# A change to a kernel

A Trainium2 kernel in raw Bass for eight cores. Each change is traced through the code before it is run; then its result is given, and at the end why.

## The inputs

From the reference program:

~~~python
D_MODEL = 1024
BATCH = 4
SEQ = 4096
DEPTH = 2
DEC_BATCH = 32
DEC_SEQ = 32
PAST_LEN = 4096
CHUNK = 64
N_MIXERS = 2
N_ATTN_LAYERS = (DEPTH + 1) // 2
N_GMLP_LAYERS = DEPTH // 2
HEAD_DIM = 64
N_HEADS = D_MODEL // HEAD_DIM
N_KV_HEADS = 4
GQA_GROUP = N_HEADS // N_KV_HEADS
WINDOW = 128
WIN_CHUNKS = WINDOW // CHUNK
QKV_DIM = (N_HEADS + 2 * N_KV_HEADS) * HEAD_DIM
GMLP_CHUNK = 128
GMLP_HALF = 3 * D_MODEL
GMLP_GROUPS = 8
GMLP_GROUP_DIM = GMLP_HALF // GMLP_GROUPS
D_FF = 4 * D_MODEL
PLE_DIM = 256
EPS = 1e-6
NEG_INF = -1e30
kernel_name = 'hybrid_swa_sink_gmlp_stream_step'
def setup_inputs(seed: int = 0) -> dict:
    key = jax.random.key(seed)
    ks = jax.random.split(key, 24)
    f32 = jnp.float32
    nrm = lambda k, shape, scale: jax.random.normal(k, shape, f32) * scale
    win_rows = min(WINDOW, PAST_LEN)
    return {
        'x_prompt': nrm(ks[0], (BATCH, SEQ, D_MODEL), 1.0),
        'x_sample': nrm(ks[1], (DEC_BATCH, DEC_SEQ, D_MODEL), 1.0),
        'p_prompt': nrm(ks[2], (DEPTH, BATCH, SEQ, PLE_DIM), 1.0),
        'p_sample': nrm(ks[3], (DEPTH, DEC_BATCH, DEC_SEQ, PLE_DIM), 1.0),
        'cache_k': nrm(ks[4], (N_ATTN_LAYERS, DEC_BATCH, win_rows, N_KV_HEADS, HEAD_DIM), 1.0),
        'cache_v': nrm(ks[5], (N_ATTN_LAYERS, DEC_BATCH, win_rows, N_KV_HEADS, HEAD_DIM), 1.0),
        'g_mix': 1.0 + nrm(ks[6], (DEPTH, D_MODEL), 0.05),
        'g_ffn': 1.0 + nrm(ks[7], (DEPTH, D_MODEL), 0.05),
        'g_ple': 1.0 + nrm(ks[8], (DEPTH, D_MODEL), 0.05),
        'attn_w_qkv': nrm(ks[9], (N_ATTN_LAYERS, D_MODEL, QKV_DIM), D_MODEL ** -0.5),
        'attn_q_norm': 1.0 + nrm(ks[10], (N_ATTN_LAYERS, HEAD_DIM), 0.05),
        'attn_k_norm': 1.0 + nrm(ks[11], (N_ATTN_LAYERS, HEAD_DIM), 0.05),
        'attn_sinks': nrm(ks[12], (N_ATTN_LAYERS, N_HEADS), 1.0),
        'attn_w_o': nrm(ks[13], (N_ATTN_LAYERS, N_HEADS * HEAD_DIM, D_MODEL), (N_HEADS * HEAD_DIM) ** -0.5),
        'gmlp_w_uv': nrm(ks[14], (N_GMLP_LAYERS, D_MODEL, 2 * GMLP_HALF), D_MODEL ** -0.5),
        'gmlp_v_norm': 1.0 + nrm(ks[15], (N_GMLP_LAYERS, GMLP_HALF), 0.05),
        'gmlp_w_s': nrm(ks[16], (N_GMLP_LAYERS, GMLP_GROUPS, GMLP_CHUNK, GMLP_CHUNK), 0.5 * GMLP_CHUNK ** -0.5),
        'gmlp_b_s': 1.0 + nrm(ks[17], (N_GMLP_LAYERS, GMLP_GROUPS, GMLP_CHUNK), 0.02),
        'gmlp_w_out': nrm(ks[18], (N_GMLP_LAYERS, GMLP_HALF, D_MODEL), GMLP_HALF ** -0.5),
        'ffn_w1': nrm(ks[19], (DEPTH, D_MODEL, D_FF), D_MODEL ** -0.5),
        'ffn_w2': nrm(ks[20], (DEPTH, D_FF, D_MODEL), D_FF ** -0.5),
        'ple_w_proj': nrm(ks[21], (DEPTH, PLE_DIM, D_MODEL), PLE_DIM ** -0.5),
        'ple_w_gate': nrm(ks[22], (DEPTH, D_MODEL, D_MODEL), D_MODEL ** -0.5),
    }
~~~

## The kernel

This version passes the check below. Parts that the changes do not touch are left out, as marked.

~~~python
from contextlib import ExitStack
import numpy as np
import concourse.bass as bass
import concourse.mybir as mybir
from concourse.bass_utils import run_bass_kernel_spmd
F32 = mybir.dt.float32
BF16 = mybir.dt.bfloat16
AF = mybir.ActivationFunctionType
ALU = mybir.AluOpType
AX = mybir.AxisListType
EPS = 1e-6
N_HEADS = 16
SLOPES = [2.0 ** (-8.0 * (h + 1) / N_HEADS) for h in range(N_HEADS)]
NEG = -32768.0
NST = 2
TPS = 8
TP = TPS * 128
TMAX = TP + 128
NTOK = NST * TP + 128
NWB = 6
SLOT = 4096
AW = 73728 // 2
CN_G = 0
CN_QK = 48
CN_QS = 50
CN_SINK = 58
CN_VG = 74
CN_N = 98
GCOL = {"n0": 0, "nh": 0, "gn": 8, "fn0": 16, "fn1": 24, "pn0": 32, "pn1": 40}
def groups_of(st):
    return [(0, 512), (512, 512)] + ([(TP, 128)] if st == NST - 1 else [])
def tiles_of(t0, n):
    return range(t0 // 128, (t0 + n) // 128)
def by_chunk(ph, gi):
    return ph in ("gn", "n0", "nh")
def pooled(ph, gi):
    return ph == "nh" or ph == "n0" and gi != 0
def norm_tail(st, ph, gi, lag=0):
    out = [[] for _ in range(lag)] + [([] if by_chunk(ph, gi) else [("nm", st, ph, gi)]) + [("rs", st, ph, gi)]]
    if not ph.startswith("fn"):
        out += [[("ap", st, ph, gi, c), ("ap", st, ph, gi, c + 1)] for c in range(0, 8, 2)]
    return out
def unslot(slots):
    return [s for slot in slots for s in slot]
def pairwise(x, y):
    n = max(len(x), len(y))
    return [(x[i] if i < len(x) else []) + (y[i] if i < len(y) else []) for i in range(n)]
def merged(*parts):
    live = [[list(p), float(t), 0.0] for p, t in parts]
    out = []
    while live:
        s = min(live, key=lambda x: x[2] / x[1])
        if not s[0]:
            live.remove(s)
            continue
        steps, cost = s[0].pop(0)
        s[2] += cost
        out += steps
    return out
def flat(bundles):
    return [s for steps, _ in bundles for s in steps]
def small(gi):
    return gi in ("h", 2)
def head_job(kind, st, gi, c):
    return (kind, st, gi, c // 4 * 4 if small(gi) else c)
def qkv_bundles(st, gi, n, halo=False):
    out, wait = [], []
    if small(gi):
        jobs = [("kp", st, gi, 0)] + ([] if halo else [("qp", st, gi, 0), ("qp", st, gi, 4)])
        for j in jobs:
            out.append(([j + (0,)] + wait, 2048))
            out.append(([j + (1,)], 2048))
            wait = [("hb",) + j]
            if j[0] == "kp":
                out.append(([("vp", st, gi, 0 if halo else TPS)] + wait, 2048))
                wait = []
        return out + [([], 1024), (wait, 0)]
    lag = 2 if gi == 0 else 1
    for c in [("kp", st, gi, p) for p in range(2)]:
        out.append(([c + (0,), c + (1,)], 8 * n))
        wait.append(("hb",) + c)
    for t in tiles_of(*groups_of(st)[gi]):
        out.append(([("vp", st, gi, t)] + wait[:1], 8 * 256))
        wait = wait[1:]
    for q in [("qp", st, gi, c) for c in range(8)]:
        due = len(wait) - lag + 1
        out.append(([q + (0,)] + wait[:max(due, 0)] + [q + (1,)], 8 * n))
        wait = wait[max(due, 0):] + [("hb",) + q]
    out += [([w], 512) for w in wait]
    return out
def pooled_norm(st, ph, gi):
    out = [[("psq", st, ph, gi, c)] for c in range(2)]
    out += [[("nm", st, ph, gi, c)] + ([("psq", st, ph, gi, c + 2)] if c < 6 else []) for c in range(8)]
    return out + norm_tail(st, ph, gi)
def doubled(slots):
    return [slots[i] + (slots[i + 1] if i + 1 < len(slots) else []) for i in range(0, len(slots), 2)]
def threaded(bundles, slots, first):
    out = []
    for i, (steps, cost) in enumerate(bundles):
        j = i - first
        out.append((steps + (slots[j] if 0 <= j < len(slots) else []), cost))
    return out + [(x, 512) for x in slots[max(0, len(bundles) - first):]]
def attn_bundles(st, tiles):
    units = [(t, g) for t in tiles for g in range(4)]
    out = []
    for i in range(len(units) + 3):
        if i < len(units):
            for half in range(2):
                out.append(([("sc", st) + units[i] + (half,)], 1024))
        if 2 <= i < len(units) + 2:
            out.append(([("pv", st) + units[i - 2]], 1024))
        if i >= 3 and units[i - 3][1] == 3:
            out.append(([("tr", st, units[i - 3][0])], 1024))
    return out
def sample_bundles(st):
    out = []
    for g in range(4):
        out += [([("ss", st, g, kt)], 1024) for kt in range(2)]
        if g:
            out.append(([("spv", st, g - 1)], 1300))
    out += [([], 1024), ([("spv", st, 3)], 1300), ([], 1024), ([("tr", st, TPS)], 1024)]
    return out
def wo_bundles(st, gi, n, wait=()):
    out = []
    for dc in range(8):
        out.append(([("wo", st, gi, dc, 0)], 4 * max(n, 128)))
        steps = [("wo", st, gi, dc, 1), ("cp", st, "fn0", gi, dc), ("sq", st, "fn0", gi, dc)]
        if dc == 1:
            steps += wait
        out.append((steps, 4 * max(n, 128)))
    return out, unslot(norm_tail(st, "fn0", gi))
def blocks8(kind, st, tag, ph, ng):
    seq = [(dc, gi) for dc in range(6) for gi in range(ng)] + [(dc, gi) for gi in range(ng) for dc in (6, 7)]
    out, wait = [], []
    for dc, gi in seq:
        out.append((kind, st) + tag + (dc, gi))
        out += wait
        if kind == "wx":
            out.append(("cp", st, ph, gi, dc))
        out.append(("sq", st, ph, gi, dc))
        wait = unslot(norm_tail(st, ph, gi)) if dc == 7 and gi == 0 else []
    return out, [norm_tail(st, ph, gi, gi if ng == 3 else 1) for gi in range(1, ng)]
def ffn_steps(st, l, wait):
    ng = len(groups_of(st))
    out = []
    for f in range(32):
        for gi in range(ng):
            out.append(("w1", st, l, f, gi))
            out += wait.pop(0) if wait else []
    more, tails = blocks8("w2", st, (l,), "pn%d" % l, ng)
    return out + more, tails
def ple_bundles(st, l, gi, n, wait):
# ... lines 153 to 163 left out
    if l == 1:
        return out, []
    tail = norm_tail(st, "gn", gi)
    return out, [[("sq", st, "gn", gi, 7)], [("nm", st, "gn", gi, 6)], [("nm", st, "gn", gi, 7)] + tail[0]] + tail[1:]
def gate_bundles(st, l, tails):
    grp = groups_of(st)
    out, wait = [], tails[0]
    late = []
    if len(tails) > 1:
        wait, late = pairwise(wait, tails[1][:3]), tails[1][3:]
    for gi in range(len(grp)):
        bundles, wait = ple_bundles(st, l, gi, grp[gi][1], pairwise(wait, late) if gi == 1 else wait)
        out += [list(steps) for steps, _ in bundles]
    return out, wait
def rv_tiles(s):
    return [TPS] if s[2] == 2 else list(range(TPS))
def gmlp_steps(st, wait):
    grp = groups_of(st)
    ng = len(grp)
    out = []
    for gi in range(ng):
        for j in range(2):
            for t in tiles_of(*grp[gi]):
                out.append(("vv", st, gi, j, t))
                out += wait.pop(0) if wait else []
    order = [2, 0, 1] if ng == 3 else [0, 1]
    for j in range(2, 8):
        for gi in order:
            out += [("vv", st, gi, j, t) for t in tiles_of(*grp[gi])]
            if j == 7 and gi == 2:
                out.append(("rv", st, gi))
    queue = []
    for g in range(8):
        for j in range(3):
            for gi in range(ng):
                out.append(("uu", st, g, j, gi))
                if (g, j, gi) == (0, 0, 1):
                    out.append(("rv", st, 0))
                queue.append(("sp", st, g, j, gi))
                if len(queue) > 6:
                    out.append(queue.pop(0))
    out += queue
    more, tails = blocks8("wx", st, (), "fn1", ng)
    return out + more, unslot_pairs(tails)
def unslot_pairs(tails):
    wait = []
    for t in tails:
        wait = pairwise(wait, t)
    return wait
def stage_order(st):
    last = st == NST - 1
    grp = groups_of(st)
    ng = len(grp)
    out = [("begin", st)]
    if st == 0:
        out.append(("clear", 0))
        for c in range(8):
            out += [("sq", 0, "n0", 0, c), ("nm", 0, "n0", 0, c)]
        out += unslot(norm_tail(0, "n0", 0))
        out += flat(threaded(qkv_bundles(0, 0, 512), doubled(pooled_norm(0, "nh", "h")), 9))
        out += flat(qkv_bundles(0, "h", 128, halo=True))
        rest = [(slot, 1600) for slot in pooled_norm(0, "n0", 1)]
    else:
        qkv = threaded(qkv_bundles(st, 0, 512), doubled(pooled_norm(st, "n0", 2)), 0)
        out += flat(threaded(qkv, pooled_norm(st, "n0", 1), 4))
        rest = []
    rest += qkv_bundles(st, 1, 512)
    out += merged((attn_bundles(st, range(0, 4)), 58000), (rest, 74000 if st else 92000))
    wo, wait = wo_bundles(st, 0, 512)
    if last:
        wo = qkv_bundles(st, 2, 128) + wo
    out += merged((attn_bundles(st, range(4, 8)), 58000), (wo, 45000 if last else 33000))
    wo, wait = wo_bundles(st, 1, 512, wait)
    if not last:
        out.append(("halo", st))
        out += flat(wo)
    else:
        out += merged((sample_bundles(st), 18000), (wo, 33000))
        wo, wait = wo_bundles(st, 2, 128, wait)
        out += flat(wo)
    steps, tails = ffn_steps(st, 0, [[], wait])
    out += steps
    gates, wait = gate_bundles(st, 0, tails)
    out += unslot(gates)
    steps, wait = gmlp_steps(st, wait)
    out += steps
    steps, tails = ffn_steps(st, 1, wait)
    out += steps
    gates, _ = gate_bundles(st, 1, tails)
    if not last:
        gates[1].append(("clear", 1))
        for c in range(8):
            gates[3 + c].append(("sq", 1, "n0", 0, c))
            gates[5 + c].append(("nm", 1, "n0", 0, c))
        for i, slot in enumerate(norm_tail(1, "n0", 0)):
            gates[(12, 13, 14, 14, 15)[i]] += slot
    return out + unslot(gates)
ORDER = [s for st in range(NST) for s in stage_order(st)]
class Count:
    def __init__(self):
        self.n = 0
        self.at = {}
    def mark(self, key):
        self.n += 1
        self.at[key] = self.n
    def __getitem__(self, key):
        return self.at[key]
WBLOCKS = []
for _st in range(NST):
    WBLOCKS += [("wkv", _st), ("wq0", _st), ("wq1", _st), ("wo0", _st), ("wo1", _st)]
    for _l in range(2):
        if _l == 1:
            WBLOCKS += [("v%d" % j, _st) for j in range(8)]
            WBLOCKS += [("u%d" % j, _st) for j in range(8)]
            WBLOCKS += [("x%d" % j, _st) for j in range(8)]
        WBLOCKS += [("a%d%d" % (_l, j), _st) for j in range(8)]
        WBLOCKS += [("b%d%d" % (_l, j), _st) for j in range(8)]
        WBLOCKS += [("p%d" % _l, _st), ("g%d0" % _l, _st), ("g%d1" % _l, _st)]
WIDX = {b: i for i, b in enumerate(WBLOCKS)}
def weights_of(s):
    k, st = s[0], s[1]
    if k in ("kp", "vp"):
        return ["wkv"]
    if k == "qp":
        return ["wq%d" % (s[3] // 4)]
    if k == "wo":
        return ["wo%d" % (s[3] // 4)]
    if k == "w1":
        return ["a%d%d" % (s[2], s[3] // 4)]
    if k == "w2":
        return ["b%d%d" % (s[2], s[3])]
    if k == "pg":
        return ["p%d" % s[2], "g%d%d" % (s[2], s[4] // 4)]
    if k == "vv":
        return ["v%d" % s[3]]
    if k == "uu":
# ... lines 300 to 303 left out
BANK = {}
FULL = {}
STAT = Count()
SQ = Count()
RING = {}
RINGREL = {}
PSQ = Count()
PRING = {}
SU = Count()
ACCREL = {}
RS = Count()
AP = Count()
NA = Count()
RH = Count()
AD = Count()
ADREL = {}
HID = Count()
H = Count()
PU = {}
PUREL = {}
PR = Count()
US = Count()
SSQ = Count()
RVD = Count()
RVA = Count()
GN = Count()
VG = Count()
WLAST = {}
def tabulate():
    used = [0] * 8
    filled = [0] * 8
    ring = {}
    def take(key, banks, name=None):
        name = name or tuple(banks)
        i = ring.get(name, 0)
        ring[name] = i + 1
        b = banks[i % len(banks)]
        used[b] += 1
        BANK[key] = (b, used[b])
        if key[0] not in ("rs", "hb"):
            filled[b] += 1
            FULL[key] = filled[b]
    pool = None
    pu = 0
    holder = {}
    user = {}
    nring = 0
    for s in ORDER:
        k, st = s[0], s[1]
        if k == "begin":
            pool = [0, 1, 2]
        elif k == "sq":
            SQ.mark(s)
            region = (2 if s[3] == "h" else s[3], s[2].startswith("pn"))
            if by_chunk(*s[2:4]):
                nring += 1
                RING[s] = nring
                RINGREL[nring] = ("nm",) + s[1:]
            elif s[4] == 0:
                ACCREL[s] = user.get(region)
            else:
                SU.mark(s)
                nring += 1
                RING[s] = nring
                RINGREL[nring] = s if s[4] < 7 else ("nm",) + s[1:4]
            if s[4] == 7 and region[1] and not by_chunk(*s[2:4]):
                user[region] = s
        elif k == "psq":
            PSQ.mark(s)
            PRING[PSQ.n] = ("nm",) + s[1:]
        elif k == "cp":
            NA.mark(s)
        elif k == "nm":
            bank = 5 if s[2] == "nh" else 3 if s[2] == "fn0" else 3 + s[3]
            if s[:4] == ("nm", 0, "n0", 1):
                bank = 2
            if len(s) == 4 or s[4] == 0:
                take(("rs",) + s[1:4], [bank])
            STAT.mark(s)
        elif k == "rs":
            RS.mark(s)
        elif k == "ap":
            AP.mark(s)
            user[2 if s[3] == "h" else s[3], False] = s
        elif k in ("kp", "qp"):
            if s[4] == 0:
                take(s[:4], [0, 1, 2, 6, 7] if s[2] == 0 else [0, 1] if s[2] == 2 else pool)
            else:
                hb = ("hb",) + s[:4]
                SQ.mark(hb)
                nring += 1
                RING[hb] = nring
                RINGREL[nring] = hb
        elif k == "hb":
            take(s, [3])
            STAT.mark(s)
            RH.mark(s)
            AD.mark(s)
            ADREL[AD.n] = ("job", s[1:])
        elif k == "vp":
            take(s, [0, 1, 2, 6, 7] if s[2] == 0 else [0, 1] if s[2] == 2 else pool)
        elif k == "sc":
            take(s, [4, 5] if s[2] < 4 else [4, 5, 2])
            PU[s] = (pu // 2 % 4, pu % 2)
            PUREL[s] = holder.get(PU[s])
            holder[PU[s]] = ("pv",) + s[1:4]
            pu += 1
        elif k in ("pv", "spv"):
            take(s, [6, 7])
        elif k == "tr":
            take(s, [6, 7])
        elif k == "ss":
            take(s, [4, 5, 2])
            if s[3]:
                PU[s] = (s[2], 0)
                PUREL[s] = holder.get(PU[s])
            else:
                PUREL[s] = ("spv", st, s[2] - 2) if s[2] >= 2 else None
        elif k == "wo":
            if s[4] == 0:
                take(s[:4], [0, 1])
        elif k == "w1":
            pool = [0, 1, 2, 6, 7]
            take(s, pool)
            AD.mark(s)
            HID.mark(s)
            ADREL[AD.n] = ("hid", s)
        elif k == "w2":
            take(s, pool)
            H.mark(s)
            user[s[4], False] = s
        elif k == "pg":
            take(s + ("p",), pool)
            take(s + ("g",), pool)
            AD.mark(s)
            H.mark(s)
            ADREL[AD.n] = ("h", s)
        elif k == "vv":
            take(s, pool)
            SSQ.mark(s)
        elif k == "rv":
# ... lines 445 to 452 left out
        elif k == "uu":
            take(s, pool)
            US.mark(s)
        elif k == "sp":
            take(s, pool)
            PR.mark(s)
        elif k == "wx":
            take(s, pool)
        job = {"pg": s + ("g",)}.get(k, s[:4] if k in ("kp", "qp", "wo") else s)
        for name in weights_of(s):
            WLAST[name, st] = job
tabulate()
UKEY = {n: s[1:] for s, n in US.at.items()}
def build_program():
    nc = bass.Bass("TRN2", target_bir_lowering=False)
    def din(name, shape):
        return nc.dram_tensor(name, list(shape), F32, kind="ExternalInput").ap()
    def dout(name, shape):
        return nc.dram_tensor(name, list(shape), F32, kind="ExternalOutput").ap()
    xT = din("xT", [128, 8, NTOK])
    xhT = din("xhT", [128, 8, 128])
    pTd = din("pTd", [2, 128, 2, NTOK])
    ckz = din("ckz", [128, 4, 4, 128])
# ... lines 476 to 502 left out
    def sem(name):
        return es.enter_context(nc.semaphore(name))
    def sb(name, shape, dt):
        return es.enter_context(nc.sbuf_tensor(name, list(shape), dt))
# ... lines 507 to 532 left out
    pb = [es.enter_context(nc.psum_tensor(f"pb{i}", [128, 512], F32)) for i in range(8)]
    def carve(lo, shape, dt):
# ... lines 535 to 538 left out
        else:
            ap = arena[:, lo // 2:lo // 2 + n]
            assert lo + 2 * n <= 2 * AW
        if len(shape) == 2:
            ap = ap.rearrange("p (a b) -> p a b", a=shape[0])
        elif len(shape) == 3:
            ap = ap.rearrange("p (a b c) -> p a b c", a=shape[0], b=shape[1])
        return ap
# ... lines 547 to 552 left out
    hTh = carve(46720, [8, 128], F32)
# ... lines 554 to 562 left out
    SLB = 9 * 384 * 2
# ... lines 564 to 596 left out
    kvi = sem("kv_cleared")
    wl = [sem(f"w_loaded{i}") for i in range(NWB)]
    xl = [[sem(f"x_loaded{gi}_{c}") for c in range(8)] for gi in range(3)]
    ys = [[sem(f"y_stored{gi}_{c}") for c in range(8)] for gi in range(2)]
    ys2 = sem("y_stored2")
    xpl = [sem(f"xp_loaded{c}") for c in range(8)]
    cnl = sem("cn_loaded")
    hhl = sem("halo_x_loaded")
    bl = sem("bias_loaded")
    pl = sem("p_loaded")
    wsl = sem("spatial_loaded")
# ... lines 608 to 611 left out
    N_INI = 9
    def span_all(st):
        return TP + (128 if st == NST - 1 else 0)
    P_LOADS = {(0, 0): 16, (0, 1): 32, (1, 0): 48, (1, 1): 64}
    def xcount(st, gi):
        return 16 * (st + 1) if gi < 2 else 16
    def wslot(name, st):
        i = WIDX[name, st]
        return i % NWB, 16 * (i // NWB + 1)
    def wview(name, st, a, b):
        return wring[WIDX[name, st] % NWB][:, 0:a * b].rearrange("p (c f) -> p c f", c=a)
    def hview(s, c):
        _, st, ph, gi = s[:4]
        t0, n = (0, 128) if gi == "h" else groups_of(st)[gi]
        if ph == "nh":
            return hTh[:, c, :]
        if ph == "n0" and st == 1 and gi == 0:
            return xp[:, c, :]
        return hT[:, c, t0:t0 + n]
    def rsview(ph, gi, t0, n):
        return rs_t[:, TP:TP + 128] if ph == "nh" else rs_t[:, t0:t0 + n]
    def accview(st, ph, gi):
        if ph.startswith("pn"):
            return adr[gi][:] if gi < 2 else acc2
        t0, n = (TP, 128) if gi == "h" else groups_of(st)[gi]
        return rs_t[:, t0:t0 + n]
    def span(st, gi):
        return (0, 128) if gi == "h" else groups_of(st)[gi]
    def kjob(st, t, g):
        if t < 0:
            return head_job("kp", 0, "h", g // 2)
        return head_job("kp", st, gi_of(st, t), g // 2)
    def vjob(st, t):
        if t < 0:
            return ("vp", 0, "h", 0)
        return ("vp", st, next(i for i, x in enumerate(groups_of(st)) if t in tiles_of(*x)), t)
    def head_cols(job):
        kind, st, gi, _ = job
        return (256 if kind == "kp" else 512) if small(gi) else span(st, gi)[1]
    def gi_of(st, t):
        return next(i for i, x in enumerate(groups_of(st)) if t in tiles_of(*x))
    def kv_of(st, t, g):
        if t < 0:
            return khal[:, g, :], vhal[:, g, :]
        return kz[:, g, t * 128:(t + 1) * 128], va[:, t, g, :]
    def pe_program():
        pe = nc.tensor
        seen = set()
        def first(key):
            new = key not in seen
            seen.add(key)
            return new
        def weights(name, st, a, b):
            if first((name, st)):
                slot, value = wslot(name, st)
                pe.wait_ge(wl[slot], value)
            return wview(name, st, a, b)
        def bank(job):
            b, n = BANK[job]
            if n > 1:
                pe.wait_ge(ev[b], n - 1)
            return pb[b], full[b]
        def evicted(job):
            if first(("evicted", job)):
                b, n = BANK[job]
                pe.wait_ge(ev[b], n)
        def normed(st, ph, gi, c):
            if first(("ap", st, ph, gi, c)):
                pe.wait_ge(aps, AP["ap", st, ph, gi, c])
        def copied(st, ph, gi, c):
            if first(("cp", st, ph, gi, c)):
                pe.wait_ge(nas, NA["cp", st, ph, gi, c])
        pe.wait_ge(inis, N_INI)
        for s in ORDER:
            k, st = s[0], s[1]
            if k == "nm":
# ... lines 688 to 691 left out
                if use > 1 and chunk in ((), (0,)):
                    pe.wait_ge(ev[b], use - 1)
                sq = ("sq", st, ph, gi) + (chunk or (7,))
                if pooled(ph, gi):
                    i = PSQ[("psq",) + sq[1:]]
# ... lines 697 to 704 left out
                pe.matmul(pb[b][:, 0:n], ones_d[:], x[:, 0:n], start=chunk in ((), (0,)), stop=chunk in ((), (7,))).then_inc(stat, 1)
            elif k in ("kp", "qp"):
                _, _, gi, c, half = s
                t0, n = span(st, gi)
                w = weights(weights_of(s)[0], st, 8, 512)
                if half == 0:
                    out, done = bank(s[:4])
                else:
                    b, _ = BANK[s[:4]]
                    out, done = pb[b], full[b]
                f0 = c % 4 * 128
                if small(gi):
                    many = 1 if k == "kp" else 2
                    todo = [(i, kc) for i in range(many * half, many * half + many) for kc in range(8)]
                else:
                    todo = [(0, kc) for kc in range(4 * half, 4 * half + 4)]
                for i, kc in todo:
                    normed(st, "nh" if gi == "h" else "n0", gi, kc)
                    x = nTh[:, kc, :] if gi == "h" else nT[:, kc, t0:t0 + n]
                    f = f0 + 128 * i
                    ins = pe.matmul(out[:, i * n:(i + 1) * n], w[:, kc, f:f + 128], x, start=(kc == 0), stop=(kc == 7))
                if half:
                    ins.then_inc(done, 1)
            elif k == "hb":
                n = head_cols(s[1:])
                out, _ = bank(s)
                pe.wait_ge(sqs, SQ[s])
                pe.matmul(out[:, 0:n], blk1[:], sqr[(RING[s] - 1) % 3][:, 0:n], start=True, stop=True).then_inc(stat, 1)
            elif k == "vp":
                _, _, gi, t = s
                w = weights("wkv", st, 8, 512)
                out, done = bank(s)
                for kc in range(8):
                    normed(st, "nh" if gi == "h" else "n0", gi, kc)
                    x = nTh[:, kc, :] if gi == "h" else nT[:, kc, t * 128:(t + 1) * 128]
                    ins = pe.matmul(out[:, 0:256], x, w[:, kc, 256:512], start=(kc == 0), stop=(kc == 7))
                ins.then_inc(done, 1)
            elif k == "sc":
                _, _, t, g, half = s
                if st == 0 and t == 0:
                    if first("bias"):
                        pe.wait_ge(bl, 16)
                if first(("kv", st)):
                    pe.wait_ge(kvi, 2 + 3 * st)
                if t == 0 and st == 1 and first("halo"):
                    pe.wait_ge(halos, 2)
                pbi = 2 if (st == 0 and t == 0) else 0
                out, done = bank(s)
                pe.matmul(out[:], identb[:], bias4[:, pbi:pbi + 2, :].rearrange("p a b -> p (a b)").unsqueeze(1).to_broadcast([128, 2, 256]), start=True, stop=False)
                for hl in range(2):
                    c = (g // 2) * 4 + 2 * half + hl
                    evicted(head_job("qp", st, gi_of(st, t), c))
                    for kt in range(2):
                        if t - 1 + kt >= 0 or st == 0:
                            evicted(kjob(st, t - 1 + kt, g))
                        o = hl * 256 + kt * 128
                        ins = pe.matmul(out[:, o:o + 128], kv_of(st, t - 1 + kt, g)[0], qT[:, c, t * 128:(t + 1) * 128], start=False, stop=(hl == 1 and kt == 1))
                ins.then_inc(done, 1)
            elif k == "pv":
                _, _, t, g = s
                out, done = bank(s)
                for kt in range(2):
                    if t - 1 + kt >= 0 or st == 0:
                        evicted(vjob(st, t - 1 + kt))
                for hh in range(4):
                    sc = ("sc", st, t, g, hh // 2)
                    evicted(sc)
                    slot, half = PU[sc]
                    for kt in range(2):
                        o = (hh % 2) * 256 + kt * 128
                        ins = pe.matmul(out[:, hh * 65:(hh + 1) * 65], Pu[slot][:, half, o:o + 128], kv_of(st, t - 1 + kt, g)[1], start=(kt == 0), stop=(kt == 1))
                ins.then_inc(done, 1)
            elif k == "ss":
                _, _, g, kt = s
                t = TPS
                if first("cache"):
                    pe.wait_ge(kcl, 80)
                out, done = bank(s)
                c0 = g // 2 * 4
                pe.matmul(out[:], identb[:], bias4[:, 4 + (kt == 0), :].unsqueeze(1).to_broadcast([128, 4, 128]), start=True, stop=False)
                evicted(head_job("qp", st, gi_of(st, t), c0))
                if kt:
                    evicted(kjob(st, t, g))
                    ins = pe.matmul(out[:].rearrange("p (h q) -> p h q", h=4), kz[:, g, t * 128:(t + 1) * 128], qT[:, c0:c0 + 4, t * 128:(t + 1) * 128], start=False, stop=True)
                else:
                    oq = out[:].rearrange("p (h b q) -> p h b q", h=4, b=4)
# ... lines 791 to 794 left out
            elif k == "spv":
                _, _, g = s
                out, done = bank(s)
                evicted(vjob(st, TPS))
                for kt in range(2):
                    evicted(("ss", st, g, kt))
                slot, half = PU["ss", st, g, 1]
                for hh in range(4):
                    for kt in range(5):
                        x = pz[g % 2][:, kt * 512 + hh * 128:kt * 512 + (hh + 1) * 128] if kt < 4 else Pu[slot][:, half, hh * 128:(hh + 1) * 128]
                        v = vca[:, kt, g, :] if kt < 4 else va[:, TPS, g, :]
                        ins = pe.matmul(out[:, hh * 65:(hh + 1) * 65], x, v, start=(kt == 0), stop=(kt == 4))
                ins.then_inc(done, 1)
            elif k == "tr":
                _, _, t = s
                sample = t == TPS
                for g in range(4):
                    evicted(("spv", st, g) if sample else ("pv", st, t, g))
                out, done = bank(s)
                bv = out[:].bitcast(BF16)
                ot = otok[0 if sample else t % 2]
# ... lines 816 to 818 left out
            elif k == "wo":
# ... lines 820 to 824 left out
                if half == 0:
                    out, done = bank(s[:4])
                else:
                    b, _ = BANK[s[:4]]
# ... lines 829 to 833 left out
            elif k == "w1":
                _, _, l, f, gi = s
                t0, n = span(st, gi)
                w = weights("a%d%d" % (l, f // 4), st, 8, 512)
                out, done = bank(s)
                for kc in range(8):
                    copied(st, "fn%d" % l, gi, kc)
                    ins = pe.matmul(out[:, 0:n], w[:, kc, f % 4 * 128:(f % 4 + 1) * 128], nT[:, kc, t0:t0 + n], start=(kc == 0), stop=(kc == 7))
                ins.then_inc(done, 1)
            elif k == "w2":
                _, _, l, dc, gi = s
                t0, n = span(st, gi)
                w = weights("b%d%d" % (l, dc), st, 32, 128)
                out, done = bank(s)
                for f in range(32):
                    if f in (0, 28, 29, 30, 31) and first(("hid", st, l, gi, f)):
                        pe.wait_ge(hids, HID["w1", st, l, f if f else 27, gi])
                    ins = pe.matmul(out[:, 0:n], w[:, f, :], hid[:, f, t0:t0 + n], start=(f == 0), stop=(f == 31))
                ins.then_inc(done, 1)
            elif k == "pg":
                _, _, l, gi, dc = s
                t0, n = span(st, gi)
                wp = weights("p%d" % l, st, 2, 1024)
                if first(("pT", st, l)):
                    pe.wait_ge(pl, P_LOADS[st, l])
                out, done = bank(s + ("p",))
                for kc in range(2):
                    ins = pe.matmul(out[:, 0:n], wp[:, kc, dc * 128:(dc + 1) * 128], pT[:, kc, t0:t0 + n], start=(kc == 0), stop=(kc == 1))
                ins.then_inc(done, 1)
                wg = weights("g%d%d" % (l, dc // 4), st, 8, 512)
                out, done = bank(s + ("g",))
                for kc in range(8):
                    normed(st, "pn%d" % l, gi, kc)
                    ins = pe.matmul(out[:, 0:n], wg[:, kc, dc % 4 * 128:(dc % 4 + 1) * 128], nT[:, kc, t0:t0 + n], start=(kc == 0), stop=(kc == 7))
                ins.then_inc(done, 1)
            elif k == "vv":
                _, _, gi, j, t = s
                w = weights("v%d" % j, st, 8, 384)
                out, done = bank(s)
                for kc in range(8):
                    normed(st, "gn", gi, kc)
                    ins = pe.matmul(out[:, 0:384], nT[:, kc, t * 128:(t + 1) * 128], w[:, kc, :], start=(kc == 0), stop=(kc == 7))
                ins.then_inc(done, 1)
            elif k == "uu":
                _, _, g, j, gi = s
                t0, n = span(st, gi)
                w = weights("u%d" % g, st, 8, 384)
                out, done = bank(s)
                for kc in range(8):
                    ins = pe.matmul(out[:, 0:n], w[:, kc, j * 128:(j + 1) * 128], nT[:, kc, t0:t0 + n], start=(kc == 0), stop=(kc == 7))
                ins.then_inc(done, 1)
            elif k == "sp":
                _, _, g, j, gi = s
                t0, n = span(st, gi)
                out, done = bank(s)
                if first("spatial"):
                    pe.wait_ge(setup2, 2)
                for i, t in enumerate(tiles_of(t0, n)):
                    if first(("gn", st, t)):
                        pe.wait_ge(gns, GN[st, t])
# ... lines 894 to 906 left out
    def act_program():
        act = nc.scalar
        def square(key, src, n):
            i = RING[key]
            if i > 3:
                user = RINGREL[i - 3]
                if user[0] == "sq":
                    act.wait_ge(sus, SU[user])
                else:
                    act.wait_ge(stat, STAT[user])
            act.activation(sqr[(i - 1) % 3][:, 0:n], src, AF.Square).then_inc(sqs, 1)
        def ad_slot(key):
            i = AD[key]
            if i > 3:
                how, of = ADREL[i - 3]
                if how == "job":
                    b, n = BANK[of]
                    act.wait_ge(ev[b], n)
                elif how == "hid":
                    act.wait_ge(hids, HID[of])
                else:
                    act.wait_ge(hs, H[of])
            return adr[(i - 1) % 3]
# ... lines 930 to 932 left out
        for s in ORDER:
            k, st = s[0], s[1]
            if k == "sq":
# ... lines 936 to 951 left out
                if c == 0 and not by_chunk(ph, gi):
                    if ph == "fn1" and st == NST - 1:
                        act.wait_ge(gst, 128)
                    if ph.startswith("pn"):
                        act.wait_ge(hids, HID["w1", st, int(ph[2]), 31, len(groups_of(st)) - 1])
                    user = ACCREL[s]
                    if user and user[0] == "ap":
# ... lines 959 to 973 left out
            elif k == "rs":
# ... lines 975 to 978 left out
                act.wait_ge(stat, STAT[("nm", st, ph, gi) + ((7,) if by_chunk(ph, gi) else ())])
                act.activation(r, pb[b][:, 0:n], AF.Ln, bias=epsb[:], scale=1.0).then_inc(ev[b], 1)
                act.wait_ge(ev[b], use)
                act.activation(r, r, AF.Exp, scale=(-1.0 if ph.startswith("fn") else -0.5)).then_inc(rss, 1)
# ... lines 983 to 988 left out
            elif k == "hb":
# ... lines 990 to 992 left out
                act.wait_ge(stat, STAT[s])
                act.activation(r[:, 0:n], pb[b][:, 0:n], AF.Ln, bias=epsb[:], scale=1.0).then_inc(ev[b], 1)
                act.wait_ge(ev[b], use)
                act.activation(r[:, 0:n], r[:, 0:n], AF.Exp, scale=-0.5).then_inc(rhs_, 1)
# ... lines 997 to 1043 left out
            elif k == "rv":
                tl = rv_tiles(s)
                v = rsv_t[:, tl[0]:tl[-1] + 1]
                act.wait_ge(rvd, RVD[st, tl[-1]])
                act.activation(v, v, AF.Ln, bias=epsb[:], scale=1.0 / 3072).then_inc(rva, 1)
                act.wait_ge(rva, RVA[s + ("ln",)])
                act.activation(v, v, AF.Exp, scale=-0.5).then_inc(rva, 1)
# ... lines 1051 to 1058 left out
    def dve_program():
# ... lines 1060 to 1074 left out
        for s in ORDER:
# ... lines 1076 to 1197 left out
            elif k == "sp":
# ... lines 1199 to 1207 left out
                x = pb[b][:, 0:n].rearrange("p (t i) -> p t i", i=i)
                bias = bbc[:, g * 128:g * 128 + i].unsqueeze(1).to_broadcast([128, n // i, i])
                dve.scalar_tensor_tensor(sg[:, 0:n].rearrange("p (t i) -> p t i", i=i), x, cnt[:, CN_VG + cc:CN_VG + cc + 1], bias, ALU.mult, ALU.add).then_inc(ev[b], 1)
                dve.wait_ge(ev[b], use)
                ub, un = BANK[("uu",) + s[1:]]
# ... lines 1213 to 1215 left out
    def pool_program():
# ... lines 1217 to 1219 left out
        pool.affine_select(out=adr[0][:, 0:128], in_=adr[0][:, 0:128], pattern=[[-1, 128]], compare_op=ALU.not_equal, fill=1.0, base=0, channel_multiplier=1).then_inc(pinis, 1)
        source = {"wkv": w_kv, "wq0": w_q[0], "wq1": w_q[1], "wo0": w_o[0], "wo1": w_o[1]}
        for j in range(8):
            source.update({"v%d" % j: w_v[j], "u%d" % j: w_u[j], "x%d" % j: w_x[j]})
# ... lines 1224 to 1227 left out
        def load_p(st, l):
            n = span_all(st)
            pool.dma_start(out=pT[:, :, 0:n], in_=pTd[l, :, :, st * TP:st * TP + n]).then_inc(pl, 16)
        def load_block(i):
# ... lines 1232 to 1242 left out
            if i == 0:
                for c in range(2):
                    pool.wait_ge(xl[0][c], 16)
            pool.dma_start(out=wview(name, st, a, f), in_=src).then_inc(wl[i % NWB], 16)
        for i in range(3):
            load_block(i)
        pool.dma_start(out=bias4[:], in_=cbias).then_inc(bl, 16)
        after = {("psq", 0, "n0", 1, 7): [3, 4, 5]}
        for i in range(NWB, len(WBLOCKS)):
            job = WLAST[WBLOCKS[i - NWB]]
            job = job[:-1] if job[0] == "pg" else job
            if WBLOCKS[i] in (("wo0", 1), ("wo1", 1), ("a00", 1)):
                job = ("psq", 1, "n0", 1, 7)
            after.setdefault(job, []).append(i)
        for s in ORDER:
# ... lines 1258 to 1267 left out
            elif s == ("tr", NST - 1, 0):
# ... lines 1269 to 1271 left out
                pool.wait_ge(kvi, 5)
                for b4 in range(4):
                    pool.dma_start(out=vca[:, b4, :, 0:64], in_=cvv[:, b4, :, :]).then_inc(kcl, 16)
                pool.wait_ge(aps, AP["ap", NST - 1, "n0", 0, 7])
                for i in range(2):
                    pool.memset(pz[i], 0.0).then_inc(pzs, 1)
            elif s[0] == "psq":
                _, st, ph, gi, c = s
                n = span(st, gi)[1]
                i = PSQ[s]
                if i > 2:
                    pool.wait_ge(stat, STAT[PRING[i - 2]])
                if ph == "nh":
                    pool.wait_ge(hhl, 16)
                else:
                    pool.wait_ge(xl[gi][c], xcount(st, gi))
                pool.tensor_tensor(tph[(i - 1) % 2][:, 0:n], hview(s, c), hview(s, c), ALU.mult).then_inc(psqs, 1)
            if s[0] == "sq" and s[4] > 0 and not by_chunk(*s[2:4]):
                _, st, ph, gi, c = s
                n = span(st, gi)[1]
                x = sqr[(RING[s] - 1) % 3][:, 0:n]
                pool.wait_ge(sqs, SQ[s])
                if c > 1:
                    pool.wait_ge(sus, SU["sq", st, ph, gi, c - 1])
                pool.tensor_tensor(x if c == 7 else accview(st, ph, gi), accview(st, ph, gi), x, ALU.add).then_inc(sus, 1)
            job = s[:4] if s[0] in ("qp", "wo") and s[4] else s
            for i in after.pop(job, []):
                load_block(i)
                if i == NWB - 1:
                    load_p(0, 0)
        assert not after
    def sp_program():
        sp = nc.sync
        def load_x(st, gi, c):
            t0, n = groups_of(1)[gi]
            sp.dma_start(out=hT[:, c, t0:t0 + n], in_=xT[:, c, st * TP + t0:st * TP + t0 + n]).then_inc(xl[gi][c], 16)
        sp.dma_start(out=cnt[:], in_=cn).then_inc(cnl, 16)
        for c in range(8):
            load_x(0, 0, c)
        sp.wait_ge(wl[WIDX["wq0", 0]], 16)
        sp.dma_start(out=hTh, in_=xhT).then_inc(hhl, 16)
        sp.wait_ge(wl[WIDX["wq1", 0]], 16)
        for c in range(8):
            load_x(0, 1, c)
        for c in range(8):
            sp.wait_ge(xl[1][c], 16)
        sp.dma_start(out=wsf, in_=wsT.rearrange("s p g i -> p s g i")).then_inc(wsl, 16)
        sp.dma_start(out=trl, in_=trilT).then_inc(wsl, 16)
        sp.dma_start(out=bbc[:], in_=bsd.partition_broadcast(128)).then_inc(wsl, 16)
        sp.dma_start(out=nks0, in_=ck[:, 32:128, :]).then_inc(outs, 16)
        sp.dma_start(out=nvs0, in_=cv[:, 32:128, :]).then_inc(outs, 16)
        for c in range(8):
            load_x(1, 2, c)
        for s in ORDER:
            k, st = s[0], s[1]
            if k == "vp" and s[2] != "h" and st == NST - 1 and s[3] >= TPS - 1:
                i = s[3] - TPS + 1
                sp.wait_ge(nvst, i + 1)
                sp.dma_start(out=nvs1 if i else nvp, in_=stg[i]).then_inc(outs, 16)
            elif k == "hb" and s[1:] == ("kp", NST - 1, 2, 0):
                sp.wait_ge(kfs, 4)
                sp.dma_start(out=nkT, in_=kf32).then_inc(outs, 16)
            elif k == "rv" and s[2] == 2:
                for j in range(8):
                    sp.wait_ge(vgs, j + 1)
                    sp.dma_start(out=gvs[:, j * 384:(j + 1) * 384], in_=vgr[j]).then_inc(gst, 16)
            elif k == "vv" and s == ("vv", NST - 1, 0, 2, 0):
                sp.wait_ge(aps, AP["ap", st, "gn", 2, 7])
                for j in range(8):
                    sp.dma_start(out=vgr[j], in_=vgd[j * 384:(j + 1) * 384].partition_broadcast(128)).then_inc(vgl, 16)
            elif k == "w2" and s == ("w2", 0, 1, 7, 1):
                sp.wait_ge(hs, H[s])
                for c in range(8):
                    sp.dma_start(out=xp[:, c, :], in_=xT[:, c, TP:TP + 512]).then_inc(xpl[c], 16)
            elif k == "pg" and s[2] == 1:
                _, _, _, gi, dc = s
                t0, n = span(st, gi)
                sp.wait_ge(hs, H[s])
                sp.dma_start(out=yT[:, dc, st * TP + t0:st * TP + t0 + n], in_=hT[:, dc, t0:t0 + n]).then_inc(ys[gi][dc] if gi < 2 else ys2, 16)
                if st == 0 and dc >= 2:
                    for c in range(dc - 2, dc - 1 if dc < 7 else 8):
                        sp.wait_ge(ys[gi][c], 16)
                        load_x(1, gi, c)
        for gi in range(2):
# ... lines 1356 to 1382 left out
_PROG = {}
def make_in_maps(inp, n_cores):
# ... lines 1385 to 1389 left out
    def kblocks(w, cols):
        k, n = w.shape
        return np.ascontiguousarray(w.reshape(k // 128, 128, n // cols, cols).transpose(2, 1, 0, 3))
# ... lines 1393 to 1403 left out
    qk = np.stack([np.tile(f(inp["attn_q_norm"])[0], 2), np.tile(f(inp["attn_k_norm"])[0], 2)], 1)
# ... lines 1405 to 1413 left out
    for core in range(n_cores):
# ... lines 1415 to 1418 left out
        m["xT"] = tok(np.concatenate([xp[b, hf * half:(hf + 1) * half], xs1], 0))
        m["xhT"] = tok(xp[b, half - 128:half]) if hf == 1 else np.zeros((128, 8, 128), np.float32)
        m["pTd"] = np.stack([tok(np.concatenate([pp[l, b, hf * half:(hf + 1) * half], ps_[l, 4 * core:4 * core + 4].reshape(128, 256)], 0)) for l in range(2)])
        ckc = ckk[4 * core:4 * core + 4]
# ... lines 1423 to 1463 left out
def kernel(**inputs):
    n_cores = 8
    if "p" not in _PROG:
        _PROG["p"] = build_program()
    nc = _PROG["p"]
    in_maps = make_in_maps(inputs, n_cores)
    res = run_bass_kernel_spmd(nc, in_maps, core_ids=list(range(n_cores)))
    return assemble(res.results, n_cores)
~~~

## The check

Each version is built for the chip and then run in the instruction-level simulator with its race detector on. The run must end, and the outputs must be finite and agree with the reference within bounds. A version can fail by a data race, a semaphore race, a deadlock, NaN or inf, wrong values, a read of memory that it has not written, or a refusal by the build. The simulator fills memory that was never written with NaN and refuses most reads of bytes that still belong to an earlier tile.

## Change 1, to the kernel above

~~~diff
--- before.py
+++ after.py
@@ -220,15 +220,17 @@
         for c in range(8):
             out += [("sq", 0, "n0", 0, c), ("nm", 0, "n0", 0, c)]
         out += unslot(norm_tail(0, "n0", 0))
-        out += flat(threaded(qkv_bundles(0, 0, 512), doubled(pooled_norm(0, "nh", "h")), 9))
-        out += flat(qkv_bundles(0, "h", 128, halo=True))
-        rest = [(slot, 1600) for slot in pooled_norm(0, "n0", 1)]
+        qkv = qkv_bundles(0, 0, 512)
+        slots = pooled_norm(0, "n0", 1)
+        out += flat(threaded(qkv, slots[:len(qkv) - 8], 8))
+        rest = [(slot, 1600) for slot in slots[len(qkv) - 8:] + doubled(pooled_norm(0, "nh", "h"))]
+        rest += qkv_bundles(0, "h", 128, halo=True)
     else:
-        qkv = threaded(qkv_bundles(st, 0, 512), doubled(pooled_norm(st, "n0", 2)), 0)
-        out += flat(threaded(qkv, pooled_norm(st, "n0", 1), 4))
+        slots = pooled_norm(st, "n0", 1) + doubled(norm_tail(st, "n0", 2)[1:])
+        out += flat(threaded(qkv_bundles(st, 0, 512), slots, 0))
         rest = []
     rest += qkv_bundles(st, 1, 512)
-    out += merged((attn_bundles(st, range(0, 4)), 58000), (rest, 74000 if st else 92000))
+    out += merged((attn_bundles(st, range(0, 4) if st else (1, 2, 3, 0)), 58000), (rest, 74000 if st else 92000))
     wo, wait = wo_bundles(st, 0, 512)
     if last:
         wo = qkv_bundles(st, 2, 128) + wo
@@ -257,6 +259,9 @@
             gates[5 + c].append(("nm", 1, "n0", 0, c))
         for i, slot in enumerate(norm_tail(1, "n0", 0)):
             gates[(12, 13, 14, 14, 15)[i]] += slot
+        for i, slot in enumerate(pooled_norm(1, "n0", 2)[:10]):
+            gates[2 + i] += slot
+        gates[12] += norm_tail(1, "n0", 2)[0]
     return out + unslot(gates)
 ORDER = [s for st in range(NST) for s in stage_order(st)]
 class Count:
@@ -374,7 +379,7 @@
         elif k == "cp":
             NA.mark(s)
         elif k == "nm":
-            bank = 5 if s[2] == "nh" else 3 if s[2] == "fn0" else 3 + s[3]
+            bank = 2 if s[2] == "nh" else 3 if s[2] == "fn0" else 3 + s[3]
             if s[:4] == ("nm", 0, "n0", 1):
                 bank = 2
             if len(s) == 4 or s[4] == 0:
@@ -387,7 +392,7 @@
             user[2 if s[3] == "h" else s[3], False] = s
         elif k in ("kp", "qp"):
             if s[4] == 0:
-                take(s[:4], [0, 1, 2, 6, 7] if s[2] == 0 else [0, 1] if s[2] == 2 else pool)
+                take(s[:4], [0, 1, 6, 7] if s[2] == 0 else [0, 1] if s[2] == 2 else pool)
             else:
                 hb = ("hb",) + s[:4]
                 SQ.mark(hb)
@@ -401,7 +406,7 @@
             AD.mark(s)
             ADREL[AD.n] = ("job", s[1:])
         elif k == "vp":
-            take(s, [0, 1, 2, 6, 7] if s[2] == 0 else [0, 1] if s[2] == 2 else pool)
+            take(s, [2, 5] if s[2] == 0 else [0, 1] if s[2] == 2 else [2])
         elif k == "sc":
             take(s, [4, 5] if s[2] < 4 else [4, 5, 2])
             PU[s] = (pu // 2 % 4, pu % 2)
@@ -741,9 +746,8 @@
                 ins.then_inc(done, 1)
             elif k == "sc":
                 _, _, t, g, half = s
-                if st == 0 and t == 0:
-                    if first("bias"):
-                        pe.wait_ge(bl, 16)
+                if first("bias"):
+                    pe.wait_ge(bl, 16)
                 if first(("kv", st)):
                     pe.wait_ge(kvi, 2 + 3 * st)
                 if t == 0 and st == 1 and first("halo"):
@@ -1308,11 +1312,10 @@
         sp.dma_start(out=cnt[:], in_=cn).then_inc(cnl, 16)
         for c in range(8):
             load_x(0, 0, c)
-        sp.wait_ge(wl[WIDX["wq0", 0]], 16)
-        sp.dma_start(out=hTh, in_=xhT).then_inc(hhl, 16)
         sp.wait_ge(wl[WIDX["wq1", 0]], 16)
         for c in range(8):
             load_x(0, 1, c)
+        sp.dma_start(out=hTh, in_=xhT).then_inc(hhl, 16)
         for c in range(8):
             sp.wait_ge(xl[1][c], 16)
         sp.dma_start(out=wsf, in_=wsT.rearrange("s p g i -> p s g i")).then_inc(wsl, 16)
~~~

### Trace

1. The diff, in order.
 - `stage_order`, stage 0: group 1's pooled norm moves into the tail of group 0's QKV (from bundle 8). Its remainder, the halo norm and the halo QKV go into `rest`, merged with attention.
 - `stage_order`, stage 1: group 1's norm is threaded from bundle 0, followed by only the `ap` steps of group 2.
 - Attention of stage 0 runs tiles in the order 1, 2, 3, 0.
 - Gates of layer 1, stage 0: they take `psq`/`nm` of (1, n0, 2) at slots 2 to 11, and its `rs` at slot 12.
 - `tabulate`: the `nh` bank goes from 5 to 2. Group 0 `kp`/`qp` use [0,1,6,7]. `vp` uses [2,5] for group 0 and [2] for groups 1 and "h".
 - `sc`: the wait on `bl` is taken at the first `sc` of any tile.
 - SP: `hTh` is loaded after group 1's x.

2. Stage 0 threading. `qkv_bundles(0,0,512)` gives 2 kp, 4 vp and 8 qp bundles. The lag of 2 leaves two trailing hb bundles, so the length is 16. `slots[:8]` lands on bundles 8 to 15: psq 0 and 1, then nm 0 to 5 with psq 2 to 7. `rest` gets nm 6, nm 7, rs and four ap slots (7 slots), then the eight doubled nh slots. Nothing is lost or repeated.

3. Does anything take bank 2 while (0, n0, 1) accumulates there from nm 0 to nm 7? vp of group 0 sits in bundles 2 to 5, before bundle 10. The kp/qp of group 0 no longer include bank 2. Attention tiles 0 to 3 use `[4, 5]` for sc and `[6, 7]` for pv and tr. The halo nm chain comes after `rs` of n0 1 in `rest`. The halo kp, with pool [0,1,2], comes after the halo rs. No other group opens in bank 2 inside either chain; the Trainium skill's PSUM page says an intruding `first_mm` there would clear the accumulation bits, and none intrudes.

4. Bank turnover: `bank()` waits `ev[b]` for n−1, and the first nm chunk waits `use - 1`. `take` numbers all users of a bank in ORDER, the new lists [2,5] and [2] included, since `used[b]` is per bank. Bank 5 goes from vp of group 0 to sc through these waits. `FULL` skips rs and hb, and numbers the others in the same PE order. The counts agree.

5. Tile order 1, 2, 3, 0: can PE meet sc of tile 0 before the halo kp? That would be a deadlock, because `evicted(kjob)` would wait on work later in PE's own stream. Tile 0 starts at unit 12. Attention cost before that: 12·2048 + 10·1024 (pv at i = 2..11) + 2·1024 (tr at i = 6 and 10) = 36864, or 0.636 of 58000. `rest` has then reached about 58470 of 92000. The norms cost 15·1600 = 24000, then halo kp 4096 and vp with hb 2048, ending at 30144. The halo jobs come well before sc of tile 0, so `evicted` refers to work already issued.

6. Tile 1 first needs keys and values of tiles 0 and 1, all group 0, finished in the threaded QKV. Tile 3 needs tiles 2 and 3. Group 1 is needed only from tile 4, in the next merge. The choice `pbi = 2` still keys on `st == 0 and t == 0`, and the unconditional `first("bias")` wait now covers tile 1.

7. Pu slots: `PU` and `PUREL` come from a running counter and `holder`, so they follow any tile order.

8. otok: `otok[... t % 2]` is used in the order 1, 0, 1, 0, and then 0 again for tile 4. tr of tile 1 is at i = 6 and pv of tile 3 starts at i = 10; tr of tile 2 is at i = 10 and pv of tile 0 starts at i = 14; tr of tile 0 ends the list before tile 4. Each reuse follows its reader in ORDER. The lines by which the evicting engine waits before overwriting `otok` are left out. A wait keyed to tile t−2 would make tile 2 wait for tile 0, but none is shown. This stays a residual doubt.

9. wo of group 0 needs tr of tiles 0 to 3. It comes after the first merge, hence after tr of tile 0 in ORDER. Its own waits are left out.

10. Pool ring: does `psq` in stage 0 stall? `psq` i waits on nm of `PRING[i - 2]`. In a doubled nh slot the order is nm0, psq2, nm1, psq3, so each wait names an earlier nm. psq 7 of (0, n0, 1) falls in bundle 15 and triggers blocks 3, 4 and 5 there, ahead of any wo.

11. SP: `hhl` now rises after eight x loads, issued after `wl` for wq1. Pool issues block 2 without depending on `hTh`, and `psq` of nh waits `hhl` at 16. No cycle.

12. Is `hTh`, now live during attention, overlaid by an attention buffer? It sits at 46720 with 4096 bytes. The neighbouring carves are left out, so no overlap can be asserted.

13. Gates of stage 0: psq of (1, n0, 2) reads hT columns 1024 to 1151, loaded once by `load_x(1, 2, c)`, and `xcount` is 16 for gi 2. Stage 0 has no group 2, so nothing overwrites the columns. nm uses bank 5, while pg's pool is [0,1,2,6,7] and the norms of groups 0 and 1 use 3 and 4. No conflict.

14. Does `rs` at slot 12 keep its value until `ap` in stage 1? `rs_t[:, TP:TP+128]` is also written by fn0 and fn1 of group 2, both later, and by nh, long before. `ACCREL` orders fn0's accumulator behind the ap. The split `[0]` and `[1:]` of `norm_tail(1,"n0",2)` covers rs and four ap slots exactly, since `by_chunk` omits the extra nm.

15. Stage 1 threading: 15 + 2 = 17 slots over 16 bundles, and the last is appended. psq of (1, n0, 1) waits `xl[1][c]` at 32. SP issues those loads after y stores of stage 0, and no stage 1 step feeds them. psq 7 still triggers wo0, wo1 and a00 of stage 1, before their use. Group 1's ap overwrites nT after stage 0 gates: it depends on nm, which PE completes after the pg matmuls.

16. Weighing: bank chains, counts and order all close on printed lines. The riskiest new access is sc of tile 0 reading `khal`, closed by `evicted(kjob(st, t - 1 + kt, g))` with the halo job placed earlier in ORDER. Remaining doubt lies in the unseen otok waits and arena layout. The forecast is that the version passes.

Verdict before the run: it passes the check (chance of passing: 69 in 100).

### Result

The version deadlocked.

~~~text
DeadlockException: Deadlock detected!
simulate(): machine quiescent with 5 timeline(s) still parked — deadlock:
  Core 0: PE waits for ACT, ACT waits for PE.
  Core 0: PE is stuck at I-8949 (EventSemaphore, just before kernel.py:745): evicted2 (Sem110) is 5 and must be >= 6. ACT I-1241 (Activation, kernel.py:1008) would add 1, but comes 1 instruction after I-1240, where ACT is stuck; 235 more instructions would add to it.
  Core 0: ACT is stuck at I-1240 (EventSemaphore, just before kernel.py:1008): full2 (Sem102) is 4 and must be >= 5. PE I-8957 (Matmult, kernel.py:745) would add 1, but comes 8 instructions after I-8949, where PE is stuck; 234 more instructions would add to it.
  Core 0: PL is stuck at I-317 (EventSemaphore, just before kernel.py:1250): full2 (Sem102) is 4 and must be >= 8. PE I-8957 (Matmult, kernel.py:745) would add 1, but comes 8 instructions after I-8949, where PE is stuck; 234 more instructions would add to it.
  Core 0: DVE is stuck at I-4894 (EventSemaphore, just before kernel.py:1110): head_rstd (Sem123) is 11 and must be >= 12. ACT I-1246 (Activation, kernel.py:1000) would add 1, but comes 6 instructions after I-1240, where ACT is stuck; 32 more instructions would add to it.
  Core 0: SP is stuck at I-83 (EventSemaphore, just before kernel.py:1348): h_added (Sem125) is 0 and must be >= 48. DVE I-5258 (TensorTensor, kernel.py:1169) would add 1, but comes 364 instructions after I-4894, where DVE is stuck; 159 more instructions would add to it.
~~~

## Trying a fix

PE waits before a `vp` matmul for `evicted2` at 6; ACT waits for the same `vp`, the fifth entry in `full2`. Bank 2 is used by `vp` tiles 0 and 2, the norms of (0, n0, 1) and nh, the halo `vp`, `kp` (0, 1, 1) from `pool`, then `vp` tile 4. That `kp` is use 6. It is freed only through its `hb`, but `qkv_bundles` puts `hb` of `kp` 0 after `vp` 4 and `hb` of `kp` 1 after `vp` 5. PE thus waits for its own later work; DVE sits at `hb` 12. The change's `else [2]` for `vp` set this off. Stage 1 repeats it: eleven picks leave the ring at bank 2 for `kp` 0. To keep the separate value bank, the repair must keep unfinished key jobs out of bank 2; `[0, 1]` for `kp`/`qp` does that.

~~~diff
--- before.py
+++ after.py
@@ -393,5 +393,5 @@
         elif k in ("kp", "qp"):
             if s[4] == 0:
-                take(s[:4], [0, 1, 6, 7] if s[2] == 0 else [0, 1] if s[2] == 2 else pool)
+                take(s[:4], [0, 1, 6, 7] if s[2] == 0 else [0, 1])
             else:
                 hb = ("hb",) + s[:4]
~~~

Each `vp` of group 1 then waits only for norms and earlier `vp` jobs in bank 2. With two banks, a `qp` reuses the bank of the job two before it, whose `hb` lies in the previous bundle, so every wait points backwards in both stages. `BANK` and `FULL` are recounted together. Both engines had passed `pv` work of tile 2, which eases the `otok` doubt; tile 0 after tile 3 and the left-out buffer overlays remain the risk. Chance of passing: 77 in 100.

The patched version passed the check.

The pass confirms that no stall is left and that the `otok` order and overlays hold in the simulator; the patched version was not run on a chip. It cures the fault but orders more than needed: `qp` of group 1 also loses bank 2, though it follows the last `vp`. "whose `hb` lies in the previous bundle" fails for the first two `qp`: they reuse `kp` banks, freed beside `vp` 4 and 5. "Both engines had passed `pv` work" guesses at left-out lines.

## Why change 1 failed

The rule that decides the case: a count that PE awaits must not depend on work later in PE's own order. It comes from `bank()`, which waits for the previous use's eviction. The passing kernel kept it by one shared rotation over `pool`: stage 0's kp 1 of group 1 fell in bank 0, reused by vp 6, after its `hb`. A chip would hang too: the Trainium skill's page on hangs lists unsatisfiable semaphore waits.

The trace in hindsight. Step 4 is true line by line but stops short: "`take` numbers all users of a bank in ORDER ... The counts agree." Consistent numbering was taken as progress. Nobody asked whether the eviction awaited depends on a later PE instruction. Step 16 is where the trace turns false: it says "bank chains, counts and order all close on printed lines", but bank 2's chain does not close, and sc of tile 0 was not the riskiest new access.

Step 3 listed bank 2's users only around the norm chains. Step 5 tested deadlock only for attention against the halo. No step ran group 1's kp and vp jobs, though the diff moved this vp from `pool` to `[2]` and left this kp on `pool`, which still holds bank 2. The line to read was `out.append(([("vp", st, gi, t)] + wait[:1], 8 * 256))`, which shows vp ahead of `hb`.

The doubts of steps 8 and 12, on `otok` and on the place of `hTh`, were reasonable, but the patched version passed with both left as they were.

Step 14 is also incomplete: among others, `rs` of gn, pn0 and pn1 for group 2 writes the same columns, all later, and its conclusion stands.

To carry over. When a change gives one kind of job its own PSUM bank list while another kind still rotates over that bank, run the rotation by hand and check that each eviction awaited needs nothing that PE issues later in its own order.
